# A change to a kernel

A Trainium2 kernel in raw Bass. Each change is traced through the code before it is run; then its result is given, and at the end why.

## The inputs

From the reference program:

~~~python
D_MODEL = 1024
BATCH = 1
SEQ = 256
DEPTH = 2
D_MIX = D_MODEL
HEAD_DIM = 64
A_HEADS = 6
A_DIM = A_HEADS * HEAD_DIM
IDX_HEADS = 4
IDX_DIM = 64
TOPK_MAX = 256
Q_BLOCK = 128
B_HEADS = 6
B_DK = 64
B_DV = 64
B_DIM = B_HEADS * B_DV
HGRN_CHUNK = 64
C_GROUPS = 4
C_DIM = D_MIX - A_DIM - B_DIM
C_GROUP_DIM = C_DIM // C_GROUPS
C_CHUNK = 128
ROPE_THETA = 10000.0
F_DENSE = 2816
N_EXPERTS = 8
TOP_K = 2
F_EXPERT = 3584
N_DENSE = (DEPTH + 1) // 2
N_MOE = DEPTH // 2
EPS = 1e-6
IN_WIDTHS = (A_DIM, HEAD_DIM, HEAD_DIM, IDX_HEADS * IDX_DIM, IDX_DIM, IDX_HEADS, B_HEADS * B_DK, B_HEADS * B_DK, B_HEADS * B_DV, B_HEADS * B_DV, 2 * C_DIM)
IN_DIM = sum(IN_WIDTHS)
NSA_HEADS = 6
NSA_KV_GROUPS = 2
NSA_REP = NSA_HEADS // NSA_KV_GROUPS
N_BRANCH = 3
CMP_LEN = 32
CMP_STRIDE = 16
CMP_HIDDEN = 2 * HEAD_DIM
SEL_BLOCK = 64
SEL_TOP_N = 16
WINDOW = 512
NSA_Q_BLOCK = 32
MLA_HEADS = 5
MLA_Q_RANK = 256
MLA_KV_RANK = 128
MLA_NOPE_DIM = 64
MLA_ROPE_DIM = 32
MLA_V_DIM = 64
def setup_inputs(seed=0):
    out = dict(first_inputs(seed))
    for name, value in second_inputs(seed + 1).items():
        if name != "x":
            out[name + "_2"] = value
    return out
def setup_inputs(seed=0):
    import zlib
    import numpy as np
    out = dict(_drawn_inputs(seed))
    spreads = {}
    factors = {'hgrn_out_norm': 5.238,
     'gmlp_vnorm_g': 7.005,
     'gmlp_vnorm_b': 5.12,
     'gmlp_b_s': 7.888,
     'ln1_gain_2': 2.981,
     'cmp_pos_k_2': 8.0,
     'cmp_pos_v_2': 11.847,
     'mla_q_norm_2': 8.0,
     'mla_kv_norm_2': 8.0,
     'ret_gn_gain_2': 6.437,
     'ln2_gain_2': 4.414}
    for name, (base, spread) in spreads.items():
        noise = np.random.default_rng([zlib.crc32(name.encode()), seed]).standard_normal(out[name].shape)
        drawn = base * np.exp(spread * noise) if base else spread * noise
        out[name] = __import__('jax').numpy.asarray(drawn.astype(out[name].dtype))
    for name, factor in factors.items():
        out[name] = (out[name] * factor).astype(out[name].dtype)
    return out
~~~

## The kernel

This version passes the check below. Parts that the changes do not touch are left out, as marked.

~~~python
from contextlib import ExitStack
import numpy as np
import concourse.bass as bass
from concourse import mybir
F32 = mybir.dt.float32
I32 = mybir.dt.int32
ALU = mybir.AluOpType
ACT = mybir.ActivationFunctionType
AX = mybir.AxisListType.X
P = 128
S = 256
D = 1024
KD = D // P
DEPTH = 2
HD = 64
EPS = 1e-6
NEG = -1e30
TAKEN = -3e38
TOPK = 64
F_DENSE, F_EXPERT, D_FF, NE = 2816, 3584, 4096, 8
# ... lines 21 to 25 left out
def constants():
    parts = []
# ... lines 28 to 43 left out
    def turn(heads, at, half):
# ... lines 45 to 54 left out
    def rates(theta, dim, heads, at, width=P):
# ... lines 56 to 70 left out
    decay = np.zeros((P, 5, 384), np.float64)
# ... lines 72 to 86 left out
    at = [0, 0, 0]
    for tile, name, rows in ((0, "c", 8), (0, "g_norm_mix", 16), (0, "g_norm_ffn", 16), (0, "g_final", 8),
                             (0, "ln1_gain_2", 16), (0, "ln2_gain_2", 16), (0, "final_gain_2", 8),
                             (0, "mla_q_norm_2", 4), (0, "mla_kv_norm_2", 2), (0, "hgrn_lb_logits", 6),
                             (1, "b_ada", 96), (2, "cmp_pos_k_2", 32), (2, "cmp_pos_v_2", 32)):
# ... lines 92 to 94 left out
    for name, rows in (("onorm", 2), ("ret_gain", 6)):
# ... lines 96 to 100 left out
IN2 = [(0, 512), (512, 1024), (1024, 1426), (1426, 1906), (1906, 2226), (2226, 2546), (2546, 2866)]
# ... lines 102 to 107 left out
def stream_items():
    before = [("ada", 0, i) for i in range(4)]
    experts, after = [], []
    for layer in range(DEPTH):
# ... lines 112 to 125 left out
    before.append(("router",))
    n = len(ffn_groups(F_EXPERT))
    for g in range(n):
        experts += [("egate", g), ("eup", g)]
        if g:
# ... lines 131 to 138 stand in the diff
            if g:
                after.append(("mdown", layer, g - 1))
        after.append(("mdown", layer, n - 1))
    assert len(experts) % SLOTS == 0
    return before, experts, after
# ... lines 144 to 152 left out
    def up(self, engine, *name):
        self.last[engine] = self.last.get(engine, 0) + 1
        if name:
            assert (engine, *name) not in self.names, name
            self.names[(engine, *name)] = self.last[engine]
        return 1
    def at(self, engine, *name):
        if self.known is None:
            return 1
        return self.known[(engine, *name)]
    def now(self, engine):
        return self.last[engine]
def program(nc, given, out, known, stop=None, dumps=None):
    count = Counts(known)
    up, at, now = count.up, count.at, count.now
    with ExitStack() as ctx:
        def sb(name, shape, dt=F32):
            return ctx.enter_context(nc.sbuf_tensor(name, shape, dt))
        def sem(name):
            return ctx.enter_context(nc.semaphore(name))
# ... lines 173 to 178 left out
        mixT = sb("mixT", [P, KD, S])
# ... lines 180 to 184 left out
        table = sb("table", [P, 4, 2, S])
        SCR = sb("scratch", [P, 13200])
        acc = ctx.enter_context(nc.psum_tensor("acc", [P, 4, 512], F32))
        wrk = ctx.enter_context(nc.psum_tensor("wrk", [P, 4, 512], F32))
        def K(name):
            o, n = CONST[name]
            return const[:, o:o + n]
# ... lines 192 to 208 left out
        freed_by_pe = sem("freed_by_pe")
        freed_by_dve = sem("freed_by_dve")
        pe_done, act_done = sem("pe_done"), sem("act_done")
        dve_done, pool_done = sem("dve_done"), sem("pool_done")
# ... lines 213 to 228 left out
        def note(n, item):
# ... lines 230 to 233 left out
            elif kind in ("up", "eup", "mup"):
                width = {"up": F_DENSE, "eup": F_EXPERT, "mup": D_FF}[kind]
                counts["up"] += ffn_groups(width)[item[-1]][1] // P
# ... lines 237 to 255 left out
        def freeing(item):
            assert free[PLACE[item]][0] is freed_by_pe
            return free[PLACE[item]][1]
        def slot_of(item):
            return ring[:, PLACE[item] % SLOTS, :]
# ... lines 261 to 399 left out
        ident, ones, headsum = K("ident"), K("ones"), K("headsum")
        rstd = mixT[:, 0, :]
        def settle(eng, name, s):
            eng.wait_ge(s, now(name))
# ... lines 404 to 524 left out
        def norm_act(act, tag, wait_x, scale_of, shift_of, place=None, wait_scale=()):
            place = hT if place is None else place
            for s, v in wait_x:
                act.wait_ge(s, v)
            act.activation(hT[:, :, :], xT[:, :, :], ACT.Square).then_inc(act_done, up("act", "squares", tag))
# ... lines 530 to 536 left out
        def norm_pe(pe, tag):
            pe.wait_ge(act_done, at("act", "squares", tag))
            for k in range(KD):
                mm = pe.matmul(wrk[:, 3, 0:S], ones, hT[:, k, :], start=(k == 0), stop=(k == KD - 1))
            mm.then_inc(pe_done, up("pe", "sum of squares", tag))
        def norm_dve(dve, tag):
            dve.wait_ge(pe_done, at("pe", "sum of squares", tag))
            dve.tensor_scalar(rstd, wrk[:, 3, 0:S], 1.0 / D, EPS, ALU.mult, ALU.add).then_inc(dve_done, up("dve", "mean square", tag))
# ... lines 545 to 548 left out
        def root_act(act, wait, name, place):
            act.wait_ge(dve_done, wait)
            act.activation(place, place, ACT.Sqrt).then_inc(act_done, up("act", *name))
# ... lines 552 to 564 stand in the diff
                else:
                    t = T0 if mode == "t0" else T1
                    mm = pe.matmul(acc[:, bank, 0:m], hT[:, k, t], cols(k), start=(k == 0), stop=(k == KD - 1))
            if i + 1 == len(plan) or plan[i + 1][1] != item:
# ... lines 569 to 575 stand in the diff
            else:
                act.wait_ge(pe_done, at("pe", "proj", tag, name))
# ... lines 578 to 605 stand in the diff
            for h, item in enumerate(items):
                w = w_cols(item, 512)
# ... lines 608 to 614 left out
                mm.then_inc(freed_by_pe, 1)
# ... lines 616 to 626 left out
        Z = lambda o, *shape: carve(SCR, o, *shape)
# ... lines 628 to 643 left out
        def att_turn_pe(pe, tag, u, b):
            pe.wait_ge(dve_done, at("dve", "probs", tag, u))
            if u >= 2:
                pe.wait_ge(act_done, at("act", "probT", tag, u - 2))
            if b["kind"] == "cmp":
                for t, (lo, hi) in enumerate(spans("cmp")):
                    mm = pe.transpose(wrk[0:15, 2 + u % 2, t * P:(t + 1) * P], a_prob[tag[0]][u % 2][:, lo:hi], ident)
            else:
                for j in range(3):
                    mm = pe.transpose(wrk[:, 2 + u % 2, j * P:(j + 1) * P], a_prob[tag[0]][u % 2][:, j * P:(j + 1) * P], ident)
# ... lines 654 to 659 stand in the diff
            o = acc[p0:p0 + HD, head % 2, 0:S]
            if b["kind"] == "cmp":
                mm = pe.matmul(o, b["v"](0), a_probT[tag[0]][u % 2][0:15, 0:S], start=b["first"], stop=b["last"], skip_group_check=True)
            else:
                pe.matmul(o, b["v"](0), a_probT[tag[0]][u % 2][:, 0:S], start=b["first"], stop=False, skip_group_check=True)
# ... lines 665 to 687 stand in the diff
                for s, v in b["mask_ready"]:
                    dve.wait_ge(s, v)
                if u >= 2:
                    dve.wait_ge(act_done, at("act", "exp", tag, u - 2))
                for t, (lo, hi) in enumerate(spans(b["kind"])):
                    dve.tensor_tensor_reduce(out=a_score[tag[0]][u % 2][:, lo:hi], in0=wrk[:, u % 2, lo:hi], in1=b["mask"][:, lo:hi],
                                             scale=b["scale"], scalar=3 * NEG, op0=ALU.add, op1=ALU.max,
# ... lines 695 to 717 left out
            masked(0, branches[0])
            for u, b in enumerate(branches):
                if u + 1 < len(branches):
                    masked(u + 1, branches[u + 1])
# ... lines 722 to 732 stand in the diff
                    act.wait_ge(pe_done, at("pe", "turned", tag, u - 2))
                for t, (lo, hi) in enumerate(spans(b["kind"])):
                    act.activation(a_prob[tag[0]][u % 2][:, lo:hi], a_score[tag[0]][u % 2][:, lo:hi], ACT.Exp, bias=a_stat(u, 1)[:, t:t + 1],
                                   accum_out=a_stat(u, 2)[:, t:t + 1])\
                       .then_inc(act_done, up("act", "exp", tag, u) if t else up("act"))
            exps(0, branches[0])
# ... lines 739 to 744 stand in the diff
                if b["kind"] == "cmp":
                    ins = act.activation(a_probT[tag[0]][u % 2][0:15, 0:S], wrk[0:15, 2 + u % 2, 0:S], ACT.Copy)
                else:
                    ins = act.activation(a_probT[tag[0]][u % 2], wrk[:, 2 + u % 2, 0:384], ACT.Copy)
                ins.then_inc(act_done, up("act", "probT", tag, u))
# ... lines 750 to 782 left out
        def index_pe(pe, l):
            pe.wait_ge(dve_done, at("dve", "states", l, 2))
            for h in range(4):
                p0 = HD * (h % 2)
                q, k = s_iq[p0:p0 + HD, h // 2, :], s_ik[p0:p0 + HD, 0, :]
                pe.matmul(wrk[:, h, 0:P], q[:, T0], k[:, T0], start=True, stop=True)
                pe.matmul(wrk[:, h, P:384], q[:, T1], k[:, 0:S], start=True, stop=True)\
                  .then_inc(pe_done, up("pe", "index", l, h))
        def index_act(act, l):
            for h in range(4):
                act.wait_ge(pe_done, at("pe", "index", l, h))
                if h >= 2:
                    act.wait_ge(dve_done, at("dve", "index", l, h - 2))
                act.activation(s_relu[h % 2], wrk[:, h, 0:384], ACT.Relu, scale=IDX_SCALE).then_inc(act_done, up("act", "index", l, h))
        IDX_SCALE = float(HD) ** -0.5
        QT = ((0, P), (P, 384))
        def index_dve(dve, l):
            for h in range(4):
                dve.wait_ge(act_done, at("act", "index", l, h))
                for t, (lo, hi) in enumerate(QT):
# ... lines 803 to 807 left out
                    ins.then_inc(dve_done, up("dve", "index", l, h) if t else up("dve"))
                settle(dve, "dve", dve_done)
            dve.tensor_tensor(s_work, s_work, K("causal"), ALU.add).then_inc(dve_done, up("dve"))
            for _ in range(TOPK // 8):
                settle(dve, "dve", dve_done)
                for t, (lo, hi) in enumerate(QT):
                    dve.max(stat[:, 8 * t:8 * t + 8], s_work[:, lo:hi]).then_inc(dve_done, up("dve"))
# ... lines 815 to 822 left out
        def branches1(l):
            out = []
            for h in range(6):
                p0, j = HD * (h % 2), h // 2
                out.append(dict(q=s_q[p0:p0 + HD, j, :], k=s_k[p0:p0 + HD, 0, :], v=lambda t: s_v[:, t, :], mask=s_mask,
                                kind="causal", scale=float(HD) ** -0.5, gate=None, first=True, last=True, p0=p0,
                                place=mixT[p0:p0 + HD, j, :],
                                ready=[(dve_done, at("dve", "rope", ("1", l), "ak")), (act_done, at("act", "index", l, 3))] if h == 0 else [],
                                mask_ready=[(dve_done, at("dve", "mask", l))] if h == 0 else []))
# ... lines 832 to 836 left out
        def gmlp_pe(pe, l):
# ... lines 838 to 845 left out
            for j in range(2):
                for p in range(2):
                    i, p0 = 2 * j + p, HD * p
# ... lines 849 to 945 left out
        def inter_pe(pe, l):
            for a in range(3):
                pe.wait_ge(dve_done, at("dve", "states", l, 2))
                for b in range(NB):
                    for h in range(2):
                        rows = slice(HD * h, HD * h + HD)
# ... lines 952 to 1033 left out
        def states_dve(dve, l):
# ... lines 1035 to 1037 left out
            for b in range(1, NB):
                settle(dve, "dve", dve_done)
                for a in range(3):
                    bank = wrk[:, 2 * a + (b - 1) // 8, :] if a < 2 else acc[:, 2 + (b - 1) // 8, :]
# ... lines 1042 to 1087 left out
        def ffn_down_pe(pe, g, width, item, base, gbase, tag):
# ... lines 1089 to 1098 left out
            mm.then_inc(freed_by_pe, 1)
# ... lines 1100 to 1116 left out
        def dense_dve(dve):
            groups = ffn_groups(F_DENSE)
            for g, (f, n) in enumerate(groups):
                if g >= 2:
                    dve.wait_ge(freed_by_pe, freeing(("down", g - 2)))
# ... lines 1122 to 1130 left out
            dve.wait_ge(freed_by_pe, freeing(("down", len(groups) - 1)))
# ... lines 1132 to 1144 left out
        def act_from(wait_names):
            return lambda name: at("act", "proj", wait_names, name)
# ... lines 1147 to 1149 left out
        def block1_pe(pe, l):
# ... lines 1151 to 1157 left out
                    ada_pe(pe, 0, i)
            pe.wait_ge(act_done, at("act", "h", ("mix", l), KD - 1))
# ... lines 1160 to 1166 stand in the diff
                    turn_values_pe(pe, l)
                j = i - FIRST_BAND
# ... lines 1169 to 1183 left out
        def block1_act(act, l):
            tag = ("1", l)
# ... lines 1186 to 1192 stand in the diff
                    turned_values_act(act, l)
                j = i - FIRST_BAND
# ... lines 1195 to 1247 left out
        def route_pe(pe):
# ... lines 1249 to 1255 left out
            mm.then_inc(freed_by_pe, 1)
# ... lines 1257 to 1282 left out
                dve.tensor_tensor(m_cmp[2 + t], m_cmp[2 + t], K("before").rearrange("p (a b) -> p a b", a=NE), ALU.mult)\
# ... lines 1284 to 1317 left out
        def experts_pe(pe):
# ... lines 1319 to 1349 left out
            def expert(e, blocks):
                width = blocks * P
# ... lines 1352 to 1379 left out
        def experts_act(act):
            n = len(ffn_groups(F_EXPERT))
            def expert(e, blocks):
                width = blocks * P
# ... lines 1384 to 1398 left out
        def experts_dve(dve):
            def expert(e, blocks):
                width = blocks * P
# ... lines 1402 to 1406 left out
                for i in range(UP_TILES):
                    g, j = i // 4, i % 4
                    if j == 0 and g >= 2:
                        dve.wait_ge(freed_by_pe, e * FREED + freeing(("edown", g - 2)))
# ... lines 1411 to 1426 left out
        l_cq, l_ckv, l_kpe = Z(2344, 2, S), Z(2856, 1, S), Z(3112, 1, S)
# ... lines 1428 to 1430 left out
        l_tmp = Z(7800, 640)
        n_blk = Z(8448, 2, 16, 30)
        l_k = flat_h[:, 0:1280].rearrange("p (h t) -> p h t", h=5)
        l_v = flat_h[:, 1280:1920].rearrange("p (t n) -> p t n", t=2)
        def plan2(l):
            items = [("in2", l, i) for i in range(len(IN2))]
            w = [w_cols(items[i], b - a) for i, (a, b) in enumerate(IN2)]
            def cols(i, c, n):
                return lambda k: w[i][:, k, c:c + n]
            def tile(name, i, c, place, func=ACT.Copy, scale=1.0, m=P, p0=0):
                return (name, items[i], "f", cols(i, c, m), m, p0, [(place[p0:p0 + m], func, scale)])
            def rows(name, i, c, n, place, func=ACT.Copy):
                return [(f"{name}{t}", items[i], f"t{t}", cols(i, c, n), n, 0, [(place[:, t, 0:n], func, 1.0)]) for t in range(2)]
            def heads5(name, i, c, place, func=ACT.Copy, scale=1.0):
                return [tile(name + "0", i, c, place[:, 0, :], func, scale, HD, HD),
                        tile(name + "1", i, c + HD, place[:, 1, :], func, scale),
                        tile(name + "2", i, c + HD + P, place[:, 2, :], func, scale)]
            plan = [tile(f"nq{j}", 0, P * j, n_q[:, j, :]) for j in range(3)] + [tile("nkc", 0, 384, n_kc[:, 0, :])]
            plan += [tile("nvc", 1, 0, n_vc[:, 0, :]), tile("nks", 1, 128, n_ks[:, 0, :])]
            plan += rows("nvs", 1, 256, P, n_vs) + [tile("nkw", 1, 384, n_kw[:, 0, :])]
            plan += rows("nvw", 2, 0, P, n_vw) + rows("ng", 2, 128, 18, n_gate, ACT.Sigmoid)
            plan += [tile(f"cq{j}", 2, 146 + P * j, l_cq[:, j, :]) for j in range(2)]
            plan += [tile("ckv", 3, 0, l_ckv[:, 0, :]), tile("kpe", 3, 128, l_kpe[:, 0, :], m=32, p0=64)]
            plan += heads5("rq", 3, 160, t_q) + heads5("rk", 4, 0, t_k, ACT.Copy, float(HD) ** -0.5)
            plan += rows("rv", 5, 0, 320, t_v) + heads5("rg", 6, 0, t_g, ACT.Silu)
            return plan
        def rope2(l):
            plan = [("nkc", n_kc[:, 0, :], "turn16", 2, 0, P), ("nks", n_ks[:, 0, :], "turn16", 2, 0, P),
                    ("nkw", n_kw[:, 0, :], "turn16", 2, 0, P)]
            plan += [(f"nq{j}", n_q[:, j, :], "turn16", 2, 0, P) for j in range(3)]
            plan += [("kpe", l_kpe[64:96, 0, :], "turn32", 3, 64, 32)]
            for n, z in (("rq", t_q), ("rk", t_k)):
                plan += [(n + "0", z[HD:P, 0, :], "turn64", 1, HD, HD)]
                plan += [(f"{n}{j}", z[:, j, :], "turn64", 1, 0, P) for j in (1, 2)]
# ... lines 1465 to 1471 stand in the diff
                    v = src[HD * g_:HD * g_ + HD, 0, :].rearrange("p (c b) -> p b c", b=16)
                    for par in range(2):
                        for later in range(2):
# ... lines 1475 to 1480 stand in the diff
            act.wait_ge(freed_by_pe, freeing(("cmp", l)))
            act.activation(n_kcT[:, 0:15], wrk[:, 1, 0:15], ACT.Copy).then_inc(act_done, up("act"))
            act.activation(n_vcT[0:15, :], wrk[0:15, 2, 0:P], ACT.Copy).then_inc(act_done, up("act", "compressed", l))
        def cmp_dve(dve, l):
            dve.wait_ge(act_done, at("act", "blocks", l))
# ... lines 1486 to 1500 stand in the diff
                mm = pe.matmul(wrk[HD * g_:HD * g_ + HD, 1, 0:15], w2[:, 0:HD], n_hid[:, 0, 15 * g_:15 * g_ + 15], start=True, stop=True)
            for g_ in range(2):
                mm = pe.matmul(wrk[0:15, 2, HD * g_:HD * g_ + HD], n_hid[:, 1, 15 * g_:15 * g_ + 15], w2[:, HD:P], start=True, stop=True)
            mm.then_inc(freed_by_pe, 1)
        def mla_entries(l):
            s = slot_of(("mla", l))
            uq = s[:, 0:960].rearrange("p (k f) -> p k f", k=2)
            ukv = s[:, 960:1600]
            out = []
            for h in range(5):
                out.append((f"mq{h}", 96, S, [(uq[:, k, 96 * h:96 * h + 96], l_cq[:, k, :]) for k in range(2)], l_q[0:96, h, :]))
            for h in range(5):
                out.append((f"mk{h}", HD, S, [(ukv[:, P * h:P * h + HD], l_ckv[:, 0, :])], l_k[0:HD, h, :]))
            v_cols = ukv.rearrange("p (h c) -> p h c", c=P)[:, :, HD:P]
# ... lines 1515 to 1559 stand in the diff
                dve.scalar_tensor_tensor(l_cq[:, k, :], l_cq[:, k, :], column("mla_q_norm_2", 2 * l + k), l_tmp[:, 0:S],
# ... lines 1561 to 1566 stand in the diff
                g_, i = h // 3, h % 3
                rows = slice(HD * g_, HD * g_ + HD)
                q = n_q[rows, i, :]
                for br, kind in enumerate(("cmp", "slc", "win")):
                    k = (n_kcT[rows, :], n_ks[rows, 0, :], n_kw[rows, 0, :])[br]
                    if br == 0:
                        v = lambda t, g_=g_: n_vcT[0:15, HD * g_:HD * g_ + HD]
                    else:
                        z = (None, n_vs, n_vw)[br]
                        v = lambda t, z=z, g_=g_: z[:, t, HD * g_:HD * g_ + HD]
# ... lines 1577 to 1591 stand in the diff
        def ret_at(h):
            return (h + 1) // 2, HD * ((h + 1) % 2)
        def ret_pe(pe, l):
            units = len(branches2(l))
            pe.wait_ge(act_done, at("act", "probT", ("2", l), units - 1))
            pe.wait_ge(dve_done, at("dve", "head out", ("2", l), 10))
            for h in range(6):
                if h < 5:
                    j, p0 = ret_at(h)
# ... lines 1601 to 1605 left out
                if h >= 1:
                    j, p0 = ret_at(h - 1)
                    if h < 5:
                        pe.wait_ge(dve_done, at("dve", "decayed", l, h - 1))
                    else:
                        pe.wait_ge(*free_of(PLACE[("decay", l)]))
# ... lines 1612 to 1621 left out
            pe.wait_ge(act_done, at("act", "ret squares", l))
            head_sums(t_k, "ret variances")
        def ret_act(act, l):
            act.wait_ge(pe_done, at("pe", "ret out", l, 4))
            act.activation(t_q[UPPER, 0, :], acc[UPPER, 0, 0:S], ACT.Copy).then_inc(act_done, up("act"))
            act.activation(t_q[:, 1:3, :], acc[:, 1:3, 0:S], ACT.Copy).then_inc(act_done, up("act", "ret o", l))
            act.wait_ge(dve_done, at("dve", "ret centred", l))
            act.activation(t_k[UPPER, 0, :], t_q[UPPER, 0, :], ACT.Square).then_inc(act_done, up("act"))
            act.activation(t_k[:, 1:3, :], t_q[:, 1:3, :], ACT.Square).then_inc(act_done, up("act", "ret squares", l))
# ... lines 1631 to 1633 left out
        def ret_dve(dve, l):
            decay = slot_of(("decay", l))[:, 0:5 * 384].rearrange("p (h n) -> p h n", h=5)
            dve.wait_ge(*landing(("decay", l)))
# ... lines 1637 to 1645 left out
            parts = ((UPPER, slice(0, 1), wrk[UPPER, 2:3, 0:S]),
# ... lines 1647 to 1656 left out
            for rows, tiles, sums in parts:
                dve.reciprocal(t_k[rows, tiles, :], t_k[rows, tiles, :]).then_inc(dve_done, up("dve"))
            settle(dve, "dve", dve_done)
            for rows, tiles, sums in parts:
                dve.tensor_tensor(t_q[rows, tiles, :], t_q[rows, tiles, :], t_k[rows, tiles, :], ALU.mult).then_inc(dve_done, up("dve"))
            settle(dve, "dve", dve_done)
            for j in range(3):
                rows = UPPER if j == 0 else slice(0, P)
# ... lines 1665 to 1684 left out
        def mlp_dve(dve, l):
            base = tile_base("mlp", l)
            groups = ffn_groups(D_FF)
            for g_ in range(len(groups)):
                if g_ >= 2:
                    dve.wait_ge(freed_by_pe, freeing(("mdown", l, g_ - 2)))
# ... lines 1691 to 1696 left out
            dve.wait_ge(freed_by_pe, freeing(("mdown", l, len(groups) - 1)))
# ... lines 1698 to 1700 left out
            return lambda k: column(name, 8 * l + k)
        def x_ready2(l):
# ... lines 1703 to 1721 stand in the diff
            mlp_pe(pe, l)
# ... lines 1723 to 1744 stand in the diff
            mlp_dve(dve, l)
        y_tok = flat_mix.rearrange("p (t d) -> p t d", t=2)
# ... lines 1747 to 1752 left out
        def end_act(act):
            for t in range(2):
                act.wait_ge(pe_done, at("pe", "result", t))
                act.activation(y_tok[:, t, :], flat_acc[:, t * D:(t + 1) * D], ACT.Copy).then_inc(act_done, up("act", "result", t))
        @block.sync
        def _(sp):
# ... lines 1759 to 1764 left out
        def _(act):
# ... lines 1766 to 1777 left out
        def _(pe):
# ... lines 1779 to 1790 left out
        def _(dve):
# ... lines 1792 to 1815 left out
def kernel(**inputs):
# ... lines 1817 to 1820 left out
    _, count = written(None, arrays, _bacc)
    nc, _ = written(count.names, arrays, _bacc)
    r = _run(nc, [{f"in_{name}_dram": a for name, a in arrays.items()}], core_ids=[0])
    return r.results[0]["out_0_dram"]
~~~

## The check

Each version is built for the chip and then run in the instruction-level simulator with its race detector on. The run must end, and the outputs must be finite and agree with the reference within bounds. A version can fail by a data race, a semaphore race, a deadlock, NaN or inf, wrong values, a read of memory that it has not written, or a refusal by the build. The simulator fills memory that was never written with NaN and refuses most reads of bytes that still belong to an earlier tile. The race detector takes semaphore waits and drains, with what follows from them, as order. Queue order serves between TensorE's matmuls and transposes, except in the row-tile case below; on another engine it does not order a compute instruction's write after an earlier compute instruction's read, whatever the distance. It also counts as data races, when nothing orders them, two engines on one PSUM bank and 32-partition quadrant, reads included; two matmuls from different row tiles of one tiling mode into one bank and quadrant; and two Pool instructions in which different Q7 cores both read or both write the same 16 partitions, the cores being counted from each operand's start partition. A wait on an engine's compute instruction covers its earlier compute instructions. Most reads of SBUF or PSUM bytes last written under another tensor's name are refused, padding included.

## Change 1, to the kernel above

~~~diff
--- before.py
+++ after.py
@@ -131,8 +131,8 @@
             experts.append(("edown", g - 1))
     experts.append(("edown", n - 1))
     for layer in range(DEPTH):
-        after += [("in2", layer, i) for i in range(len(IN2))]
-        after += [("cmp", layer), ("mla", layer), ("decay", layer)] + [("out2", layer, h) for h in range(2)]
+        after += [("in2", layer, i) for i in range(3)] + [("cmp", layer)]
+        after += [("in2", layer, i) for i in range(3, len(IN2))] + [("mla", layer), ("decay", layer)] + [("out2", layer, h) for h in range(2)]
         n = len(ffn_groups(D_FF))
         for g in range(n):
             after.append(("mup", layer, g))
@@ -552,13 +552,12 @@
         def inverse_root_dve(dve, name, place):
             dve.wait_ge(act_done, at("act", *name))
             dve.reciprocal(place, place).then_inc(dve_done, up("dve"))
-        def project_pe(pe, tag, plan, i):
+        def project_pe(pe, tag, plan, i, bank, bank_read):
             name, item, mode, cols, m, p0, places = plan[i]
-            bank = 2 + i % 2
             if i == 0 or plan[i - 1][1] != item:
                 pe.wait_ge(*landing(item))
-            if i >= 2:
-                pe.wait_ge(act_done, at("act", "proj", tag, plan[i - 2][0]))
+            if bank_read:
+                pe.wait_ge(*bank_read)
             for k in range(KD):
                 if mode == "f":
                     mm = pe.matmul(acc[p0:p0 + m, bank, 0:S], cols(k), hT[:, k, :], start=(k == 0), stop=(k == KD - 1))
@@ -569,7 +568,7 @@
                 mm.then_inc(freed_by_pe, 1)
             else:
                 mm.then_inc(pe_done, up("pe", "proj", tag, name))
-        def project_act(act, tag, plan, i):
+        def project_act(act, tag, plan, i, bank):
             name, item, mode, cols, m, p0, places = plan[i]
             if i + 1 == len(plan) or plan[i + 1][1] != item:
                 act.wait_ge(freed_by_pe, freeing(item))
@@ -578,28 +577,34 @@
             n = S if mode == "f" else m
             lo, hi = (p0, p0 + m) if mode == "f" else (0, P)
             for j, (place, func, scale) in enumerate(places):
-                act.activation(place, acc[lo:hi, 2 + i % 2, 0:n], func, scale=scale)\
+                act.activation(place, acc[lo:hi, bank, 0:n], func, scale=scale)\
                    .then_inc(act_done, up("act", "proj", tag, name) if j == len(places) - 1 else up("act"))
         rope_tmp = [SCR[:, 12176 + 256 * i:12176 + 256 * (i + 1)] for i in range(4)]
-        def rope_pe(pe, tag, plan, wait_names):
-            for i, (name, tile, turn, tab, p0, rows) in enumerate(plan):
-                pe.wait_ge(act_done, wait_names(name))
-                if i >= 2:
-                    pe.wait_ge(dve_done, at("dve", "rope", tag, plan[i - 2][0]))
-                pe.matmul(acc[p0:p0 + rows, i % 2, 0:S], K(turn)[p0:p0 + rows, p0:p0 + rows], tile, start=True, stop=True)\
-                  .then_inc(pe_done, up("pe", "rope", tag, name))
-        def rope_dve(dve, tag, plan, wait_names):
-            for i, (name, tile, turn, tab, p0, rows) in enumerate(plan):
-                a, b = rope_tmp[2 * (i % 2)][p0:p0 + rows], rope_tmp[2 * (i % 2) + 1][p0:p0 + rows]
-                dve.wait_ge(act_done, wait_names(name))
-                if i >= 2:
-                    dve.wait_ge(dve_done, at("dve", "rope", tag, plan[i - 2][0]))
-                dve.tensor_tensor(a, tile, table[p0:p0 + rows, tab, 0, :], ALU.mult).then_inc(dve_done, up("dve"))
-                dve.wait_ge(pe_done, at("pe", "rope", tag, name))
-                dve.tensor_tensor(b, acc[p0:p0 + rows, i % 2, 0:S], table[p0:p0 + rows, tab, 1, :], ALU.mult)\
-                   .then_inc(dve_done, up("dve"))
-                settle(dve, "dve", dve_done)
-                dve.tensor_tensor(tile, a, b, ALU.add).then_inc(dve_done, up("dve", "rope", tag, name))
+        def rope_tile_pe(pe, tag, entry, bank, bank_read, tile_ready):
+            name, tile, turn, tab, p0, rows = entry
+            pe.wait_ge(*tile_ready)
+            if bank_read:
+                pe.wait_ge(*bank_read)
+            pe.matmul(acc[p0:p0 + rows, bank, 0:S], K(turn)[p0:p0 + rows, p0:p0 + rows], tile, start=True, stop=True)\
+              .then_inc(pe_done, up("pe", "rope", tag, name))
+        def rope_tile_dve(dve, tag, i, entry, bank, tile_ready):
+            name, tile, turn, tab, p0, rows = entry
+            a, b = rope_tmp[2 * (i % 2)][p0:p0 + rows], rope_tmp[2 * (i % 2) + 1][p0:p0 + rows]
+            dve.wait_ge(*tile_ready)
+            settle(dve, "dve", dve_done)
+            dve.tensor_tensor(a, tile, table[p0:p0 + rows, tab, 0, :], ALU.mult).then_inc(dve_done, up("dve"))
+            dve.wait_ge(pe_done, at("pe", "rope", tag, name))
+            dve.tensor_tensor(b, acc[p0:p0 + rows, bank, 0:S], table[p0:p0 + rows, tab, 1, :], ALU.mult)\
+               .then_inc(dve_done, up("dve"))
+            settle(dve, "dve", dve_done)
+            dve.tensor_tensor(tile, a, b, ALU.add).then_inc(dve_done, up("dve", "rope", tag, name))
+        def rope_pe(pe, tag, plan, ready):
+            for i, entry in enumerate(plan):
+                before = (dve_done, at("dve", "rope", tag, plan[i - 2][0])) if i >= 2 else None
+                rope_tile_pe(pe, tag, entry, i % 2, before, (act_done, ready(entry[0])))
+        def rope_dve(dve, tag, plan, ready):
+            for i, entry in enumerate(plan):
+                rope_tile_dve(dve, tag, i, entry, i % 2, (act_done, ready(entry[0])))
         def outproj_pe(pe, tag, items, waits):
             for s, v in waits:
                 pe.wait_ge(s, v)
@@ -654,6 +659,8 @@
             mm.then_inc(pe_done, up("pe", "turned", tag, u))
         def att_value_pe(pe, tag, u, b, head):
             pe.wait_ge(act_done, at("act", "probT", tag, u))
+            for s, v in b.get("v_ready", ()):
+                pe.wait_ge(s, v)
             if b["first"] and head >= 2:
                 pe.wait_ge(dve_done, at("dve", "head out", tag, head - 2))
             p0 = b["p0"]
@@ -665,23 +672,24 @@
                 mm = pe.matmul(acc[p0:p0 + HD, head % 2, P:S], b["v"](1), a_probT[tag[0]][u % 2][:, S:S + P],
                                start=False, stop=b["last"], skip_group_check=True)
             mm.then_inc(pe_done, up("pe", "value", tag, u))
-        def att_pe(pe, tag, branches):
+        def att_pe(pe, tag, branches, beside=lambda u: None):
             att_scores_pe(pe, tag, 0, branches[0])
             heads = head_numbers(branches)
             for u in range(len(branches) + 1):
                 if u + 1 < len(branches):
                     att_scores_pe(pe, tag, u + 1, branches[u + 1])
-                if u < len(branches):
-                    att_turn_pe(pe, tag, u, branches[u])
                 if u >= 1:
                     att_value_pe(pe, tag, u - 1, branches[u - 1], heads[u - 1])
+                if u < len(branches):
+                    beside(u)
+                    att_turn_pe(pe, tag, u, branches[u])
         def head_numbers(branches):
             n, outs = -1, []
             for b in branches:
                 n += b["first"]
                 outs.append(n)
             return outs
-        def att_dve(dve, tag, branches):
+        def att_dve(dve, tag, branches, beside=lambda u: None):
             heads = head_numbers(branches)
             def masked(u, b):
                 dve.wait_ge(pe_done, at("pe", "scores", tag, u))
@@ -722,11 +730,12 @@
                 probs(u, b)
                 if u >= 1 and branches[u - 1]["last"]:
                     head_out(dve, tag, u - 1, branches[u - 1], heads[u - 1])
+                beside(u)
             head_out(dve, tag, len(branches) - 1, branches[-1], heads[-1])
         def head_out(dve, tag, u, b, head):
             dve.wait_ge(pe_done, at("pe", "value", tag, u))
             dve.tensor_copy(b["place"], acc[b["p0"]:b["p0"] + HD, head % 2, 0:S]).then_inc(dve_done, up("dve", "head out", tag, head))
-        def att_act(act, tag, branches):
+        def att_act(act, tag, branches, beside=lambda u: None):
             def exps(u, b):
                 act.wait_ge(dve_done, at("dve", "masked", tag, u))
                 if u >= 2:
@@ -739,6 +748,7 @@
             for u, b in enumerate(branches):
                 if u + 1 < len(branches):
                     exps(u + 1, branches[u + 1])
+                beside(u)
                 act.wait_ge(pe_done, at("pe", "turned", tag, u))
                 if u >= 2:
                     act.wait_ge(pe_done, at("pe", "value", tag, u - 2))
@@ -1160,7 +1170,8 @@
             plan = plan1(l)
             assert len(plan) == PLAN1_TILES
             for i in range(PLAN1_TILES):
-                project_pe(pe, tag, plan, i)
+                before = (act_done, at("act", "proj", tag, plan[i - 2][0])) if i >= 2 else None
+                project_pe(pe, tag, plan, i, 2 + i % 2, before)
                 if i in (FIRST_BAND - 2, FIRST_BAND - 1) and l == 0:
                     ada_pe(pe, 0, i - FIRST_BAND + 6)
                 if i == FIRST_BAND - 1:
@@ -1186,7 +1197,7 @@
             norm_act(act, ("mix", l), x_ready(l), gain_col(2 * l), mod_col(l, 0), None, [(dve_done, at("dve", "gain", l, 0))])
             plan = plan1(l)
             for i in range(PLAN1_TILES):
-                project_act(act, tag, plan, i)
+                project_act(act, tag, plan, i, 2 + i % 2)
                 if i == 3 and l == 0:
                     tables_act(act)
                 if i == FIRST_BAND - 1:
@@ -1465,7 +1476,7 @@
             return plan
         def rope_mla(l):
             return [(f"mq{h}", l_q[0:96, h, :], "turn32", 3, 0, 96) for h in range(5)]
-        def cmp_act(act, l):
+        def cmp_blocks_act(act, l):
             act.wait_ge(dve_done, at("dve", "rope", ("2", l), "nkc"))
             for a, src in enumerate((n_kc, n_vc)):
                 for g_ in range(2):
@@ -1475,6 +1486,7 @@
                             act.activation(n_blk[HD * par:HD * par + HD, a, 8 * later:8 * later + 8, 15 * g_:15 * g_ + 15],
                                            v[:, par:16:2, later:later + 15], ACT.Copy)\
                                .then_inc(act_done, up("act", "blocks", l) if (a, g_, par, later) == (1, 1, 1, 1) else up("act"))
+        def cmp_act(act, l):
             act.wait_ge(pe_done, at("pe", "hidden", l))
             act.activation(n_hid[:, :, 0:30], wrk[:, 0, 0:64].rearrange("p (a n) -> p a n", a=2)[:, :, 0:30], ACT.Gelu_apprx_tanh)\
                .then_inc(act_done, up("act", "hidden", l))
@@ -1486,15 +1498,16 @@
             for a, name in enumerate(("cmp_pos_k_2", "cmp_pos_v_2")):
                 dve.tensor_tensor(n_blk[:, a], n_blk[:, a], columns(name, 16 * l, 16).unsqueeze(2).broadcast_to([P, 16, 30]), ALU.add)\
                    .then_inc(dve_done, up("dve", "blocks", l) if a else up("dve"))
-        def cmp_pe(pe, l):
+        def cmp_hidden_pe(pe, l):
             w1 = slot_of(("cmp", l)).rearrange("p (a j h) -> p a j h", a=2, j=16)
-            w2 = slot_of(("mla", l))[:, 1600:1728]
             pe.wait_ge(*landing(("cmp", l)))
             pe.wait_ge(dve_done, at("dve", "blocks", l))
             for a in range(2):
                 for j in range(16):
                     mm = pe.matmul(wrk[:, 0, 32 * a:32 * a + 30], w1[:, a, j, :], n_blk[:, a, j, :], start=(j == 0), stop=(j == 15))
             mm.then_inc(pe_done, up("pe", "hidden", l))
+        def cmp_out_pe(pe, l):
+            w2 = slot_of(("mla", l))[:, 1600:1728]
             pe.wait_ge(*landing(("mla", l)))
             pe.wait_ge(act_done, at("act", "hidden", l))
             for g_ in range(2):
@@ -1515,45 +1528,23 @@
             for t in range(2):
                 out.append((f"mv{t}", P, 320, [(l_ckv[:, 0, t * P:(t + 1) * P], v_cols)], l_v[:, t, :]))
             return out
-        def mla_pe(pe, l):
+        l_tmp3 = Z(10752, 3, S)
+        def latent_sums_pe(pe, l, bank, bank_read):
             pe.wait_ge(act_done, at("act", "latent squares", l))
-            pe.matmul(wrk[:, 3, 0:S], ones, l_tmp3[:, 0, :], start=True, stop=False)
-            pe.matmul(wrk[:, 3, 0:S], ones, l_tmp3[:, 1, :], start=False, stop=True)
-            pe.matmul(wrk[:, 3, S:2 * S], ones, l_tmp3[:, 2, :], start=True, stop=True).then_inc(pe_done, up("pe", "latent sums", l))
-            pe.wait_ge(dve_done, at("dve", "latents", l))
-            entries = mla_entries(l)
-            for i, (name, m, n, parts, place) in enumerate(entries):
-                if i >= 4:
-                    pe.wait_ge(act_done, at("act", "mla", l, entries[i - 4][0]))
-                elif i < 3:
-                    pe.wait_ge(act_done, at("act", "compressed", l))
-                for k, (lhsT, rhs) in enumerate(parts):
-                    mm = pe.matmul(wrk[0:m, i % 4, 0:n], lhsT, rhs, start=(k == 0), stop=(k == len(parts) - 1))
-                if i == len(entries) - 1:
-                    mm.then_inc(freed_by_pe, 1)
-                else:
-                    mm.then_inc(pe_done, up("pe", "mla", l, name))
-        l_tmp3 = Z(9408, 3, S)
-        def mla_act(act, l):
+            pe.wait_ge(*bank_read)
+            pe.matmul(acc[:, bank, 0:S], ones, l_tmp3[:, 0, :], start=True, stop=False)
+            pe.matmul(acc[:, bank, 0:S], ones, l_tmp3[:, 1, :], start=False, stop=True)
+            pe.matmul(acc[:, bank, S:2 * S], ones, l_tmp3[:, 2, :], start=True, stop=True).then_inc(pe_done, up("pe", "latent sums", l))
+        def latent_squares_act(act, l):
             act.wait_ge(act_done, at("act", "proj", ("2", l), "ckv"))
             act.activation(l_tmp3[:, 0:2, :], l_cq, ACT.Square).then_inc(act_done, up("act"))
             act.activation(l_tmp3[:, 2:3, :], l_ckv, ACT.Square).then_inc(act_done, up("act", "latent squares", l))
-            root_act(act, at("dve", "latent mean squares", l), ("latent root", l), l_tmp[:, 0:512])
-            act.wait_ge(dve_done, at("dve", "rope", ("2", l), "kpe"))
-            act.wait_ge(pe_done, at("pe", "mla", l, "mq0"))
-            for h in range(5):
-                act.activation(l_k[64:96, h, :], l_kpe[64:96, 0, :], ACT.Copy).then_inc(act_done, up("act", "kpe", l) if h == 4 else up("act"))
-            for i, (name, m, n, parts, place) in enumerate(mla_entries(l)):
-                if name == "mv1":
-                    act.wait_ge(freed_by_pe, freeing(("mla", l)))
-                else:
-                    act.wait_ge(pe_done, at("pe", "mla", l, name))
-                act.activation(place, wrk[0:m, i % 4, 0:n], ACT.Copy).then_inc(act_done, up("act", "mla", l, name))
-        def mla_dve(dve, l):
+        def latent_sums_dve(dve, l, bank):
             dve.wait_ge(pe_done, at("pe", "latent sums", l))
-            dve.tensor_scalar(l_tmp[:, 0:S], wrk[:, 3, 0:S], 1.0 / 256, EPS, ALU.mult, ALU.add).then_inc(dve_done, up("dve"))
-            dve.tensor_scalar(l_tmp[:, S:2 * S], wrk[:, 3, S:2 * S], 1.0 / 128, EPS, ALU.mult, ALU.add)\
+            dve.tensor_scalar(l_tmp[:, 0:S], acc[:, bank, 0:S], 1.0 / 256, EPS, ALU.mult, ALU.add).then_inc(dve_done, up("dve"))
+            dve.tensor_scalar(l_tmp[:, S:2 * S], acc[:, bank, S:2 * S], 1.0 / 128, EPS, ALU.mult, ALU.add)\
                .then_inc(dve_done, up("dve", "latent mean squares", l))
+        def latents_dve(dve, l):
             inverse_root_dve(dve, ("latent root", l), l_tmp[:, 0:512])
             settle(dve, "dve", dve_done)
             for k in range(2):
@@ -1561,6 +1552,77 @@
                                          ALU.mult, ALU.mult).then_inc(dve_done, up("dve"))
             dve.scalar_tensor_tensor(l_ckv[:, 0, :], l_ckv[:, 0, :], column("mla_kv_norm_2", l), l_tmp[:, S:2 * S],
                                      ALU.mult, ALU.mult).then_inc(dve_done, up("dve", "latents", l))
+        def shared_key_act(act, l):
+            act.wait_ge(dve_done, at("dve", "rope", ("2", l), "kpe"))
+            for h in range(5):
+                act.activation(l_k[64:96, h, :], l_kpe[64:96, 0, :], ACT.Copy).then_inc(act_done, up("act", "kpe", l) if h == 4 else up("act"))
+        STEPS_FIRST = ("p nq0", "p nq1", "p nq2", "p nkc", "p nvc", "p nks", "r nkc", "p nvs0", "p nvs1", "r nks", "p nkw",
+                       "r nq0", "p nvw0", "r nq1", "p nvw1", "r nkw", "p ng0", "r nq2", "p ng1", "p cq0", "p cq1")
+        BESIDE = (("p ckv", "p kpe"), ("p rq0", "sums"), ("p rq1", "r kpe"), ("p rq2", "r rq0"), ("p rk0", "r rq1"),
+                  ("p rk1", "r rq2"), ("p rk2", "r rk0"), ("p rv0", "r rk1"), ("p rv1", "r rk2"), ("p rg0", "p rg1"),
+                  ("p rg2", "m mq0"), ("m mq1", "m mq2"), ("r mq0", "m mq3"), ("r mq1", "m mq4"), ("r mq2", "m mk0", "m mk1"),
+                  ("r mq3", "m mk2", "m mk3"), ("r mq4", "m mk4"), ("m mv0", "m mv1"))
+        STEPS = STEPS_FIRST + tuple(step for steps in BESIDE for step in steps)
+        def rope_step(l, name):
+            plan = rope_mla(l) if name[0] == "m" else rope2(l)
+            i = [entry[0] for entry in plan].index(name)
+            if name[0] == "m":
+                return ("mla", l), i, plan[i], (act_done, at("act", "mla", l, name))
+            return ("2", l), i, plan[i], (act_done, at("act", "proj", ("2", l), name))
+        def step_read(l, n):
+            kind, _, name = STEPS[n].partition(" ")
+            if kind == "p":
+                return act_done, at("act", "proj", ("2", l), name)
+            if kind == "m":
+                return act_done, at("act", "mla", l, name)
+            if kind == "sums":
+                return dve_done, at("dve", "latent mean squares", l)
+            return dve_done, at("dve", "rope", rope_step(l, name)[0], name)
+        def step_pe(pe, l, n):
+            kind, _, name = STEPS[n].partition(" ")
+            bank, bank_read = 2 + n % 2, step_read(l, n - 2) if n >= 2 else None
+            if kind == "p":
+                plan = plan2(l)
+                project_pe(pe, ("2", l), plan, [entry[0] for entry in plan].index(name), bank, bank_read)
+            elif kind == "r":
+                tag, i, entry, ready = rope_step(l, name)
+                rope_tile_pe(pe, tag, entry, bank, bank_read, ready)
+            elif kind == "sums":
+                latent_sums_pe(pe, l, bank, bank_read)
+            else:
+                entries = mla_entries(l)
+                _, m, width, parts, place = [entry for entry in entries if entry[0] == name][0]
+                pe.wait_ge(dve_done, at("dve", "latents", l))
+                pe.wait_ge(*bank_read)
+                for k, (lhsT, rhs) in enumerate(parts):
+                    mm = pe.matmul(acc[0:m, bank, 0:width], lhsT, rhs, start=(k == 0), stop=(k == len(parts) - 1))
+                if name == entries[-1][0]:
+                    mm.then_inc(freed_by_pe, 1)
+                else:
+                    mm.then_inc(pe_done, up("pe", "mla", l, name))
+        def step_act(act, l, n):
+            kind, _, name = STEPS[n].partition(" ")
+            if kind == "p":
+                plan = plan2(l)
+                project_act(act, ("2", l), plan, [entry[0] for entry in plan].index(name), 2 + n % 2)
+            elif kind == "m":
+                entries = mla_entries(l)
+                _, m, width, parts, place = [entry for entry in entries if entry[0] == name][0]
+                if name == entries[-1][0]:
+                    act.wait_ge(freed_by_pe, freeing(("mla", l)))
+                else:
+                    act.wait_ge(pe_done, at("pe", "mla", l, name))
+                act.activation(place, acc[0:m, 2 + n % 2, 0:width], ACT.Copy).then_inc(act_done, up("act", "mla", l, name))
+        def step_dve(dve, l, n):
+            kind, _, name = STEPS[n].partition(" ")
+            if kind == "r":
+                tag, i, entry, ready = rope_step(l, name)
+                rope_tile_dve(dve, tag, i, entry, 2 + n % 2, ready)
+            elif kind == "sums":
+                latent_sums_dve(dve, l, 2 + n % 2)
+        def steps_beside(u):
+            first = len(STEPS_FIRST) + sum(len(steps) for steps in BESIDE[:u])
+            return range(first, first + len(BESIDE[u])) if u < len(BESIDE) else ()
         def branches2(l):
             out = []
             for h in range(6):
@@ -1577,15 +1639,16 @@
                     out.append(dict(q=q, k=k, v=v, mask=K("cmp_hide") if br == 0 else K("causal"), kind="cmp" if br == 0 else "causal",
                                     scale=float(HD) ** -0.5, gate=lambda t, c=3 * h + br: n_gate[:, t, c:c + 1], first=br == 0,
                                     last=br == 2, p0=HD * (h % 2), place=mixT[HD * (h % 2):HD * (h % 2) + HD, h // 2, :],
-                                    ready=[(act_done, at("act", "mla", l, "mv1")),
-                                           (dve_done, at("dve", "rope", ("mla", l), "mq4"))] if (h, br) == (0, 0) else [],
+                                    ready=[(act_done, at("act", "compressed", l)),
+                                           (dve_done, at("dve", "rope", ("2", l), "nq2"))] if (h, br) == (0, 0) else [],
                                     mask_ready=[]))
             for h in range(5):
                 p0 = HD * (h % 2)
                 out.append(dict(q=l_q[0:96, h, :], k=l_k[0:96, h, :], v=lambda t, h=h: l_v[:, t, HD * h:HD * h + HD],
                                 mask=K("causal"), kind="causal", scale=96.0 ** -0.5, gate=None, first=True, last=True, p0=p0,
-                                place=mixT[p0:p0 + HD, 3 + h // 2, :], ready=[(act_done, at("act", "kpe", l))] if h == 0 else [],
-                                mask_ready=[]))
+                                place=mixT[p0:p0 + HD, 3 + h // 2, :], mask_ready=[],
+                                ready=[(act_done, at("act", "mla", l, "mk4")), (dve_done, at("dve", "rope", ("mla", l), "mq4"))] if h == 0 else [],
+                                v_ready=[(act_done, at("act", "mla", l, "mv1"))] if h == 0 else []))
             return out
         t_a = a_prob["2"]
         UPPER = slice(HD, P)
@@ -1703,19 +1766,21 @@
             if l == 0:
                 return [(act_done, at("act", "h", ("between",), KD - 1))]
             return [(dve_done, at("dve", "residual", ("mlp", 0), KD - 1))]
+        LATENTS_AT, SHARED_KEY_AT = 0, 11
+        assert STEPS[-1] == "m mv1" and "p rg2" in STEPS[:steps_beside(SHARED_KEY_AT)[0]]
         def block2_pe(pe, l):
             tag = ("2", l)
             norm_pe(pe, ("ln1", l))
             pe.wait_ge(act_done, at("act", "h", ("ln1", l), KD - 1))
-            plan = plan2(l)
-            for i in range(len(plan)):
-                project_pe(pe, tag, plan, i)
-            rope_pe(pe, tag, rope2(l), act_from(tag))
-            pe.wait_ge(act_done, at("act", "proj", tag, "rg2"))
-            cmp_pe(pe, l)
-            mla_pe(pe, l)
-            rope_pe(pe, ("mla", l), rope_mla(l), lambda name: at("act", "mla", l, name))
-            att_pe(pe, tag, branches2(l))
+            for n in range(len(STEPS_FIRST)):
+                if STEPS[n] == "p cq0":
+                    cmp_hidden_pe(pe, l)
+                step_pe(pe, l, n)
+            cmp_out_pe(pe, l)
+            def beside(u):
+                for n in steps_beside(u):
+                    step_pe(pe, l, n)
+            att_pe(pe, tag, branches2(l), beside)
             ret_pe(pe, l)
             outproj_pe(pe, tag, out_items("out2", l), [(dve_done, at("dve", "r out", l))])
             norm_pe(pe, ("mlp", l))
@@ -1723,22 +1788,36 @@
         def block2_act(act, l):
             tag = ("2", l)
             norm_act(act, ("ln1", l), x_ready2(l), vec_cols("ln1_gain_2", l), None)
-            plan = plan2(l)
-            for i in range(len(plan)):
-                project_act(act, tag, plan, i)
+            for n in range(len(STEPS_FIRST)):
+                step_act(act, l, n)
+                if STEPS[n] == "p nkw":
+                    cmp_blocks_act(act, l)
             cmp_act(act, l)
-            mla_act(act, l)
-            att_act(act, tag, branches2(l))
+            def beside(u):
+                for n in steps_beside(u):
+                    step_act(act, l, n)
+                if u == LATENTS_AT:
+                    latent_squares_act(act, l)
+                if u == LATENTS_AT + 2:
+                    root_act(act, at("dve", "latent mean squares", l), ("latent root", l), l_tmp[:, 0:512])
+                if u == SHARED_KEY_AT:
+                    shared_key_act(act, l)
+            att_act(act, tag, branches2(l), beside)
             ret_act(act, l)
             norm_act(act, ("mlp", l), [(dve_done, at("dve", "residual", ("out2", l), KD - 1))], vec_cols("ln2_gain_2", l), None)
         def block2_dve(dve, l):
             tag = ("2", l)
             norm_dve(dve, ("ln1", l))
-            rope_dve(dve, tag, rope2(l), act_from(tag))
-            cmp_dve(dve, l)
-            mla_dve(dve, l)
-            rope_dve(dve, ("mla", l), rope_mla(l), lambda name: at("act", "mla", l, name))
-            att_dve(dve, tag, branches2(l))
+            for n in range(len(STEPS_FIRST)):
+                step_dve(dve, l, n)
+                if STEPS[n] == "r nkw":
+                    cmp_dve(dve, l)
+            def beside(u):
+                if u == LATENTS_AT + 3:
+                    latents_dve(dve, l)
+                for n in steps_beside(u):
+                    step_dve(dve, l, n)
+            att_dve(dve, tag, branches2(l), beside)
             ret_dve(dve, l)
             residual_dve(dve, ("out2", l), None, out_waits(tag, out_items("out2", l)))
             norm_dve(dve, ("mlp", l))
~~~

### Trace

1. Hunks in order.
 - `stream_items`: ("cmp", l) moves to just after ("in2", l, 2).
 - `project_pe`/`project_act`: take `bank`/`bank_read`.
 - rope: split per tile, with an added `settle`.
 - `att_value_pe`: `v_ready`.
 - `att_pe`: value(u-1), then `beside(u)`, then turn(u).
 - `att_dve`/`att_act`: `beside(u)`.
 - block 1 callers: pass the old banks.
 - cmp: split into blocks, hidden and out parts.
 - `l_tmp3`: 9408 becomes 10752; MLA sums and projections move from wrk to acc 2/3.
 - STEPS tables: 21 first steps, then 18 BESIDE groups.
 - `branches2`: readiness changes.
 - block 2: drivers rewritten.

2. Do the release counts still follow the stream? The new order is in2_0, in2_1, in2_2, cmp, in2_3 to in2_6, mla. PE's last tiles are nkc (3), nkw (10), cq1 (20), then `cmp_out_pe`, then rq2, rk2, rv1, rg2, mv1. Each `mm.then_inc(freed_by_pe, 1)` comes in stream order. The p steps also keep `plan2` order, so the landing test on `plan[i - 1][1]` holds.

3. Can `cmp_out_pe`, with `pe.wait_ge(*landing(("mla", l)))`, block? mla is eight items after in2_0. With s slots, its load needs item 8-s released. At that point in2_0, in2_1 and in2_2 are free, so s of at least 6 suffices. The value of SLOTS is left out. `assert len(experts) % SLOTS == 0` with 7 groups gives 21 items, so, with more than one slot, 3, 7 or 21. A slot holds 4096 floats, 16 KiB, so 21 slots cannot fit in SBUF. Seven take 112 KiB, beside 51.6 KiB of scratch and small tensors. Three would need in2_4 free and would hang. The heavy sharing of hT, mixT and scratch bytes agrees with seven, and in2_1 is then enough. This is inferred, and stays a residual risk.

4. acc banks 2 and 3. Step n uses `2 + n % 2` and waits `step_read(l, n - 2)`. Step 24 (sums) uses bank 2 after ACT read kpe (22). Step 26 (r kpe) waits for "latent mean squares" (24). Step 45 (r mq0) waits for the ACT copy of mq1 (43). Step 58 (mv1) waits for mk4 (56). Every bank has one reader, finished before the next matmul. Attention values use acc 0/1, scores wrk 0/1, turns wrk 2/3. The skill's PSUM page says different banks do not collide. The last steps' readers come before ACT's last probT and DVE's head out 10, which `ret_pe` waits for.

5. First part. `cmp_blocks_act` waits only for DVE rope nkc; is ACT's own write of n_vc (step 4) ordered before its read? PE's r nkc is step 6 and waits for step 4's ACT read, "proj nvc". DVE waits for that matmul, and ACT waits for DVE. The chain covers n_vc. `cmp_dve` follows r nkw (15); PE hidden runs before p cq0 (19), when its inputs are issued. PE's `cmp_out_pe` waits for ACT "hidden", which ACT issues after cq1 (20), already issued on PE. No cycle.

6. Attention cycles, trip u=0. PE: scores 0, scores 1, steps 21 and 22, turn 0. ACT: exp 0, exp 1, steps 21 and 22, latent squares, probT 0. DVE: masked 0, masked 1, probs 0. Trip 1: PE scores 2, value 0, rq0, sums, turn 1; latent squares were issued at trip 0. DVE reads the sums after probs 1. Trip 2: ACT's root waits for those. Trip 3: DVE `latents_dve` waits for the root. m mq0 comes at trip 10. DVE's `head_out(u-1)` stands before its `beside(u)`, and PE issues value(u-1) before its own `beside(u)`, so the reordered value closes that loop.

7. Last groups. Trip 16 holds r mq4 (55) and mk4 (56); trip 17 holds mv0, mv1. Scores of unit 18, the first MLA head, are issued at PE trip 17 before `beside(17)`. They wait for mk4 and rope mq4, both issued at trip 16 on every engine. Value 18 is at trip 19 and waits for mv1 of trip 17. The ACT count of mk4 also covers kpe copies at trip 11. Order is met here.

8. l_k and l_v are hT bytes. The old wait on "mla mq0" is gone from the shared key copies; can ACT overwrite hT while a projection reads it? p rg2 is step 41, group 10. It is the last tile of in2_6, so `project_act` waits `freeing(item)` at trip 10. `shared_key_act` runs at trip 11, and mk0 at 14. All projection matmuls are complete by then.

9. Scratch overlap: which bytes must now live during attention? l_tmp is 7800 to 8440, rope_tmp 12176 to 13200, l_tmp3 10752 to 11520. n_blk is 8448 to 9408. The a_score, a_prob and a_probT places are left out; six buffers of 384 are 2304, and 8448 + 2304 = 10752 exactly, the new start of l_tmp3. That fits a layout in which n_blk dies first: score 0 waits for "compressed", after the last n_blk read. The exact lines are not printed.

10. Latents: `latents_dve` writes l_cq and l_ckv after waiting for the root on ACT, which follows ACT's squares, so neither the projection write nor the square read is open. PE's mq matmuls wait "latents". The two `start=True` groups in bank 2 use disjoint columns, with the first one finished, so clearing bits does no harm.

11. Ropes: `settle` now waits for all DVE work before a rope_tmp buffer is reused, across both plans. The tile is overwritten only after "rope" on PE. NSA starts on rope nq2 (17), later than r nks, r nkw, nq0, nq1, and on "compressed", later than n_gate and values. Every `plan2` tile, all 13 `rope2` entries and 5 MLA ropes appear once in STEPS, so names resolve.

12. Block 1: banks and waits are the same as before, plus a settle. Value(u-1) needs probT(u-1), whose turn was issued one trip earlier, so that order is free too.

13. Weighing: the riskiest new access is the shared key copy into hT bytes, closed by ACT's wait on the release of in2_6. What remains is the unseen slot count at the mla landing and the unseen attention scratch addresses; both fit the printed numbers. The forecast is a pass.

Verdict before the run: it passes the check (chance of passing: 80 in 100).

### Result

The version passed the check.

## Why change 1 passed

A near version deadlocked:

~~~text
DeadlockException: Deadlock detected!
simulate(): machine quiescent with 5 timeline(s) still parked — deadlock:
  Core 0: ACT waits for DVE, DVE waits for PE, PE waits for ACT.
  The program has branches, so an instruction said to be still to come may never run.
  Core 0: ACT is stuck at I-1527 (EventSemaphore, just before kernel.py:742): dve_done (Sem112) is 1050 and must be >= 1053. DVE I-11613 (ISA, kernel.py:699) would add 1, but comes 2 instructions after I-10529, where DVE is stuck; 405 more instructions would add to it.
[cut]
~~~

From that version to this one:

~~~diff
--- before.py
+++ after.py
@@ -660,4 +660,6 @@
         def att_value_pe(pe, tag, u, b, head):
             pe.wait_ge(act_done, at("act", "probT", tag, u))
+            for s, v in b.get("v_ready", ()):
+                pe.wait_ge(s, v)
             if b["first"] and head >= 2:
                 pe.wait_ge(dve_done, at("dve", "head out", tag, head - 2))
@@ -1645,7 +1647,7 @@
                 out.append(dict(q=l_q[0:96, h, :], k=l_k[0:96, h, :], v=lambda t, h=h: l_v[:, t, HD * h:HD * h + HD],
                                 mask=K("causal"), kind="causal", scale=96.0 ** -0.5, gate=None, first=True, last=True, p0=p0,
-                                place=mixT[p0:p0 + HD, 3 + h // 2, :], ready=[(act_done, at("act", "mla", l, "mv1")),
-                                                                                        (dve_done, at("dve", "rope", ("mla", l), "mq4"))] if h == 0 else [],
-                                mask_ready=[]))
+                                place=mixT[p0:p0 + HD, 3 + h // 2, :], mask_ready=[],
+                                ready=[(act_done, at("act", "mla", l, "mk4")), (dve_done, at("dve", "rope", ("mla", l), "mq4"))] if h == 0 else [],
+                                v_ready=[(act_done, at("act", "mla", l, "mv1"))] if h == 0 else []))
             return out
         t_a = a_prob["2"]
~~~

The easiest place to break is the first MLA head. `branches2` lists six heads times three branches first, so this head is unit 18.

`att_pe` issues its scores at trip 17, before `beside(17)`. Both MLA value projections, `("m mv0", "m mv1")`, sit in that last group. The scores therefore may wait only for work of trip 16 or earlier. The printed `ready` names "mk4" and rope "mq4", both of trip 16. The wait for "mv1" sits in `v_ready`, which `att_value_pe` takes at trip 19.

The near version had "mv1" in `ready`. PE then waits at scores 18 for an ACT copy whose matmul PE itself issues later, in `beside(17)`. ACT cannot reach that copy either: `exps(18)` comes before `beside(17)` and waits for DVE "masked", which waits for PE "scores".

That is the printed ring: "ACT waits for DVE, DVE waits for PE, PE waits for ACT". ACT lacks `dve_done` 1053, and DVE I-11613 would add to it. The message names no unit, but the two differing hunks change only the waits of unit 18, and the version with them passed.

The rule comes from the code: each engine issues its stream in order, so a wait must not depend on an instruction behind it.

On a chip. No chip run of this version is shown, and a pass in the simulator leaves that open.

The trace in hindsight. Step 7 decided it: scores 18 need only trip 16 work, and value 18 takes "mv1" at trip 19. It did not say that "mv1" among the scores' waits would close a ring.

Step 12 is false in part: "banks and waits are the same as before". The `rope_dve` wait on the rope of `plan[i - 2]` is gone, and the new `settle` covers it.

Step 3 inferred seven slots from left-out lines, and step 9 guessed the attention scratch layout. The pass shows that neither doubt led to a fault in this run; it confirms neither number.

To carry over. When projections are interleaved with attention units, compare each readiness wait with the trip in which every engine issues its producer. Scores issued one unit ahead must not wait for a group that the same PE stream issues after them.
